# A change to a kernel

A Trainium2 kernel in raw Bass for eight cores. Each change is traced through the code before it is run; then its result is given, and at the end why.

## The inputs

From the reference program:

~~~python
D_MODEL = 1024
BATCH = 8
SEQ = 2048
DEPTH = 2
CTX_LEN = 256
GRID_W = 64
NORM_EPS = 1e-6
N_HEADS = 8
N_KV_HEADS = 2
HEAD_DIM = 64
Q_GROUP = N_HEADS // N_KV_HEADS
Q_WIDTH = N_HEADS * HEAD_DIM
KV_WIDTH = N_KV_HEADS * HEAD_DIM
ROPE_THETA = 10000.0
AXIS_PAIRS = HEAD_DIM // 4
Q_BLOCK = 128
SC_WIDTH = 256
FOURIER_GROUPS = 4
FOURIER_WIDTH = 256
FOURIER_GROUP = FOURIER_WIDTH // FOURIER_GROUPS
POOL_WINDOWS = (2, 4, 8, 16)
POOL_WIDTH = 256
POOL_GROUP = POOL_WIDTH // len(POOL_WINDOWS)
N_BRANCHES = 4
D_FF = 2816
OFF_Q = 0
OFF_K = OFF_Q + Q_WIDTH
OFF_V = OFF_K + KV_WIDTH
OFF_SC = OFF_V + KV_WIDTH
OFF_F = OFF_SC + 3 * SC_WIDTH
OFF_P = OFF_F + FOURIER_WIDTH
OFF_G = OFF_P + POOL_WIDTH
IN_WIDTH = OFF_G + N_BRANCHES * D_MODEL
def setup_inputs(seed: int = 0) -> dict:
    key = jax.random.key(seed)
    ks = jax.random.split(key, 24)
    f32 = jnp.float32
    def nrm(k, shape, scale):
        return jax.random.normal(k, shape, f32) * scale
    L, D = DEPTH, D_MODEL
    return {
        "x": nrm(ks[0], (BATCH, SEQ, D), 1.0),
        "c": nrm(ks[1], (BATCH, D), 1.0),
        "ctx": nrm(ks[2], (BATCH, CTX_LEN, D), 1.0),
        "c_ctx": nrm(ks[3], (D,), 1.0),
        "w_mod": nrm(ks[4], (L, D, 6 * D), 0.5 * D ** -0.5),
        "b_mod": nrm(ks[5], (L, 6 * D), 0.02),
        "norm1": 1.0 + nrm(ks[6], (L, D), 0.02),
        "norm2": 1.0 + nrm(ks[7], (L, D), 0.02),
        "w_in": nrm(ks[8], (L, D, IN_WIDTH), D ** -0.5),
        "conv_sc": nrm(ks[9], (L, 3, SC_WIDTH), 3 ** -0.5),
        "qk_gain": 1.0 + nrm(ks[10], (L, 2, HEAD_DIM), 0.02),
        "pool_mat": nrm(ks[11], (L, len(POOL_WINDOWS), POOL_GROUP, POOL_GROUP), POOL_GROUP ** -0.5),
        "pool_scale": 1.0 + nrm(ks[12], (L, POOL_WIDTH), 0.02),
        "w_br_attn": nrm(ks[13], (L, Q_WIDTH, D), Q_WIDTH ** -0.5),
        "w_br_sc": nrm(ks[14], (L, SC_WIDTH, D), SC_WIDTH ** -0.5),
        "w_br_f": nrm(ks[15], (L, FOURIER_WIDTH, D), FOURIER_WIDTH ** -0.5),
        "w_br_p": nrm(ks[16], (L, POOL_WIDTH, D), POOL_WIDTH ** -0.5),
        "w_out": nrm(ks[17], (L, D, D), D ** -0.5),
        "w_up": nrm(ks[18], (L, D, 2 * D_FF), D ** -0.5),
        "w_conv_ffn": nrm(ks[19], (L, 3, 2 * D_FF), 3 ** -0.5),
        "w_down": nrm(ks[20], (L, D_FF, D), D_FF ** -0.5),
        "final_norm": 1.0 + nrm(ks[21], (D,), 0.02),
    }
~~~

## The kernel

This version passes the check below. Parts that the changes do not touch are left out, as marked.

~~~python
import contextlib
import numpy as np
import ml_dtypes
import concourse.bass as bass
import concourse.mybir as mybir
from concourse.bass_utils import run_bass_kernel_spmd
F32 = mybir.dt.float32
BF16 = mybir.dt.bfloat16
AF = mybir.ActivationFunctionType
ALU = mybir.AluOpType
D = 1024
SEQ = 2048
CTX = 256
NT = SEQ + CTX
DEPTH = 2
DFF = 2816
NFF = 22
# ... lines 18 to 23 stand in the diff
    global _ns
    _off[name] = (_ns, n)
    _ns += n
_alloc("cc", 16)
_alloc("bmod", 2 * 48)
# ... lines 29 to 45 left out
def _win_cols():
    cols = []
# ... lines 48 to 68 left out
def _consts():
# ... lines 70 to 75 left out
    for p in range(128):
        half = (p // 16) % 2
# ... lines 78 to 88 left out
    for wi, w in enumerate((2, 4, 8, 16)):
        left, right = (w - 1) // 2, w // 2
        lo = np.maximum(t - left, 0)
# ... lines 92 to 124 left out
def _prep_shared(inp):
    f = lambda a: np.asarray(a, dtype=np.float32)
    cols = _win_cols()
# ... lines 128 to 139 left out
    sh["wout"] = np.ascontiguousarray(f(inp["w_out"]).reshape(DEPTH, 8, 128, 1024))
    wup = []
    for l in range(DEPTH):
        w = f(inp["w_up"][l])
        a = w[:, :DFF].reshape(D, NFF, 128)
        b = w[:, DFF:].reshape(D, NFF, 128)
        ab = np.concatenate([a, b], axis=2).reshape(D, NFF * 256)
        wup.append(_blk(ab, 256))
    sh["wup"] = np.stack(wup)
    wdn = np.zeros((DEPTH, NGRP, 128, GSZ, 1024), np.float32)
# ... lines 150 to 156 stand in the diff
    sh["rope"] = rope
    sh["dftl"] = dftl
    sh["dftc"] = dftc
    sh["identf"] = np.eye(128, dtype=np.float32)
    return sh
def _smalls(inp, b):
# ... lines 163 to 178 left out
    pm = f(inp["pool_mat"])
# ... lines 180 to 185 left out
TILE_C0 = [0, 256, 768, 1280, 1792]
TILE_W = [256, 512, 512, 512, 512]
Q_BANKS = ((0, 1), (2, 3))
NUM_BANKS, DEN_BANKS = (4, 5), (6, 7)
# ... lines 190 to 197 left out
def segments(l):
    return [(0, CTX), (CTX, SEQ)] if l < DEPTH - 1 else [(CTX, SEQ)]
def att_chunks(l):
    return [(t, j) for t in tiles_of(l) for j in range(4)]
def att_pairs(l):
    out = []
    for ci, (t, j) in enumerate(att_chunks(l)):
        kts = [0, 1] if t == 0 else list(range(2, 18)) + [0, 1]
        for n, kt in enumerate(kts):
            out.append((ci, t, j, kt, n == 0, n == len(kts) - 1))
    return out
def order():
# ... lines 210 to 214 left out
    for l in range(DEPTH):
        full = tiles_of(l)
# ... lines 217 to 223 left out
        for half in range(2):
# ... lines 225 to 252 left out
        left = list(range(24)) if l + 1 < DEPTH else []
        yield ("scores", l, 0)
        for pi, (ci, t, j, kt, first, last) in enumerate(pairs):
            if pi + 1 < len(pairs):
                yield ("scores", l, pi + 1)
            yield ("values", l, pi)
            if left and pi % 10 == 9:
                yield ("mod", l + 1, left.pop(0), Q_BANKS[pi % 2][0])
            if last:
                yield ("attend", l, ci)
        for blk in left:
            yield ("mod", l + 1, blk, None)
        for c in range(8):
            for n, t in enumerate(full):
                for i in range(4):
                    yield ("gate", l, c, t, i)
# ... lines 269 to 285 stand in the diff
        self.step = step
        self.count = 0
class Book:
    def __init__(self):
        self.events = {}
    def tick(self, line, *event):
        line.count += line.step
        self.events[event] = (line, line.count)
        return line.sem, line.step
    def at(self, *event):
        line, count = self.events.get(event, (None, 0))
        return (line.sem if line else None), count
class Ring:
    def __init__(self, n):
        self.n = n
        self.taken = 0
        self.freed = [()] * n
        self.slots = {}
    def reset(self):
        self.taken = 0
        self.freed = [()] * self.n
    def claim(self, key, *freed_by, slot=None):
        if slot is None:
            slot = self.taken % self.n
            self.taken += 1
        before = self.freed[slot]
        self.freed[slot] = freed_by
        self.slots[key] = slot
        return slot, before
    def slot(self, key):
        return self.slots.get(key, 0)
class Waiter:
# ... lines 318 to 320 left out
    def wait_ge(self, sem, count):
        if self.e is None or sem is None or count <= self.seen.get(sem.name, 0):
            return
        self.seen[sem.name] = count
        self.e.wait_ge(sem, count)
class Dry:
    def then_inc(self, sem, step):
        return self
    def matmul(self, *a, **k):
        return self
    def transpose(self, *a, **k):
        return self
    def activation(self, *a, **k):
        return self
    def tensor_tensor(self, *a, **k):
        return self
    def tensor_scalar(self, *a, **k):
        return self
    def scalar_tensor_tensor(self, *a, **k):
        return self
# ... lines 341 to 346 left out
    def dma_start(self, *a, **k):
        return self
def build_nc():
    nc = bass.Bass("TRN2", target_bir_lowering=False)
    def din(name, shape, dt=F32):
        return nc.dram_tensor(name, list(shape), dt, kind="ExternalInput").ap()
# ... lines 353 to 363 left out
    wbr_d = din("wbr", [DEPTH, 8, 128, 10, 128])
    wout_d = din("wout", [DEPTH, 8, 128, 1024])
    wup_d = din("wup", [DEPTH, NFF, 128, 8, 256])
    wdn_d = din("wdn", [DEPTH, NGRP, 128, GSZ, 1024])
    out_d = nc.dram_tensor("out", [SEQ, D], F32, kind="ExternalOutput").ap()
    es = contextlib.ExitStack()
    with es:
        def sb(name, shape, dt):
            return es.enter_context(nc.sbuf_tensor(name, list(shape), dt))
        latT = sb("latT", [128, 8, SEQ], F32)
        cxT = sb("cxT", [128, 8, CTX], F32)
# ... lines 375 to 382 stand in the diff
        modT = sb("modT", [128, DEPTH, 48, 2], F32)
        vecs = sb("vecs", [128, 2, 6, 8], F32)
# ... lines 385 to 395 stand in the diff
            return es.enter_context(nc.semaphore(name))
        const_in = [Line(semaphore(f"const_in{i}"), 16) for i in range(4)]
        x_in = [Line(semaphore(f"x_in{i}"), 16) for i in range(2)]
        weights_in = [Line(semaphore(f"weights_in{i}"), 16) for i in range(4)]
        down_in = [Line(semaphore(f"down_in{i}"), 16) for i in range(2)]
        table_in = [Line(semaphore(f"table_in{i}"), 16) for i in range(3)]
        out_done = [Line(semaphore(f"out_done{i}"), 16) for i in range(2)]
        psum_full = Line(semaphore("psum_full"), 1)
        act_wrote = Line(semaphore("act_wrote"), 1)
        dve_wrote = Line(semaphore("dve_wrote"), 1)
        pool_wrote = Line(semaphore("pool_wrote"), 1)
        lines = const_in + x_in + weights_in + down_in + table_in + out_done
        lines += [psum_full, act_wrote, dve_wrote, pool_wrote]
        book = Book()
        tick, at = book.tick, book.at
        bank = Ring(8)
        weights = Ring(4)
        tables = Ring(3)
        squares = Ring(2)
        ys = Ring(2)
        rstds = Ring(2)
        temps = Ring(2)
        probs = Ring(6)
# ... lines 419 to 425 stand in the diff
        xp = bigf[:, 0:2 * NT].rearrange("p (t c) -> p t c", t=18)
        ones = cbt[:, CB_ONES:CB_ONES + 128]
        bones = cbt[:, CB_BONES:CB_BONES + 128]
# ... lines 429 to 436 stand in the diff
            return slice(TILE_C0[t], TILE_C0[t] + TILE_W[t])
        def x_stage(g):
            return stage[:, (g % 2) * 4096:(g % 2) * 4096 + 4096].rearrange("p (t d) -> p t d", t=4)
        def weight_cols(key, half):
            w = wring[:, weights.slot(key), :].rearrange("p (k c) -> p k c", k=8)
            return w[:, :, half * 128:half * 128 + 128]
        def table(key):
            return mreg[:, tables.slot(key), :].rearrange("p (a b) -> p a b", a=2)
# ... lines 445 to 453 stand in the diff
            return big[:, kk, :] if kk < 8 else pbuf[:, kk - 8, :]
        def column(name, i):
            o = _off[name][0] + i
            return smalls[:, o:o + 1]
        def h_written(l, which, t):
            return ("h_out", l, which, t, 7)
        def tensor_program(e, w):
            def x_in_(g):
# ... lines 462 to 464 left out
                for k in range(8):
# ... lines 466 to 468 left out
                    for n in range(nt):
                        ins = e.transpose(banks[b][:, n * 128:n * 128 + 128],
                                          x_stage(g)[:, n, k * 128:k * 128 + 128], identf[:, :])
                    ins.then_inc(*tick(psum_full, "x_tr", g, k))
            def mod(l, blk, at_bank):
# ... lines 474 to 479 left out
                for half in range(2):
                    for k in range(8):
                        ins = e.matmul(banks[b][:, half * 2:half * 2 + 2], weight_cols(key, half)[:, k, :],
                                       scb[:, k, :], start=k == 0, stop=k == 7)
                ins.then_inc(*tick(psum_full, "mod_mm", l, blk))
            def norm(l, which, t):
# ... lines 486 to 494 left out
            def project(b, key, half, t):
                for k in range(8):
                    ins = e.matmul(banks[b][:, 0:TILE_W[t]], weight_cols(key, half)[:, k, :], hT[:, k, cols(t)],
                                   start=k == 0, stop=k == 7)
                return ins
            def head(l, which, j, t):
                hn = (l, which, j, t)
                W = TILE_W[t]
                key, half = (("win", l, 0), 0) if which == "k" else (("win", l, 6 + j // 2), j % 2)
# ... lines 504 to 522 left out
            def v(l, g):
# ... lines 524 to 530 left out
                for n in range(nt):
                    i = g * 4 + n
                    for k in range(8):
                        ins = e.matmul(banks[b][:, n * 128:n * 128 + 128], hT[:, k, i * 128:i * 128 + 128],
# ... lines 535 to 543 left out
            def xcs_(l, i):
# ... lines 545 to 548 left out
                for k in range(2):
                    ins = e.matmul(banks[b][:, k * 256:k * 256 + 256], big[:, 6 + k, i * 128:i * 128 + 128], bdcs,
# ... lines 551 to 577 left out
            def xp_(l, i):
# ... lines 579 to 584 left out
                for n in range(2):
                    for k in range(8):
                        ins = e.matmul(banks[b][:, n * 256:n * 256 + 256],
# ... lines 588 to 590 left out
            def band(l, ch, i0):
                lo, hi = seg_range(tile_at(i0))
# ... lines 593 to 596 left out
                for n in range(2):
# ... lines 598 to 600 left out
                    for g in range(2):
                        for q, (ii, m) in enumerate(near):
                            o = CB_BAND + ((2 * ch + g) * 5 + m) * 128
                            ins = e.matmul(banks[b][:, (n * 2 + g) * 128:(n * 2 + g) * 128 + 128],
# ... lines 605 to 607 left out
            def pm(l, ch, t):
# ... lines 609 to 616 left out
            def scores(l, pi):
                ci, t, j, kt, first, last = att_pairs(l)[pi]
# ... lines 619 to 627 left out
            def values(l, pi):
                ci, t, j, kt, first, last = att_pairs(l)[pi]
                W = TILE_W[t]
                w.wait_ge(*at("v_out", l, 4))
                for hh in range(2):
                    if first:
                        for b in (NUM_BANKS[hh], DEN_BANKS[hh]):
                            what = "num" if b in NUM_BANKS else "den"
# ... lines 636 to 643 left out
            def gate(l, c, t, i):
# ... lines 645 to 666 left out
                for kk in kks:
                    ins = e.matmul(banks[b][:, 0:W], wb[:, kk, :], branch_in(kk)[:, cols(t)], start=kk == kks[0],
                                   stop=kk == kks[-1])
                ins.then_inc(*tick(psum_full, "branch_mm", l, c, t, i))
            def out(l, c, t):
# ... lines 672 to 675 left out
                for d in range(8):
# ... lines 677 to 679 left out
                    e.matmul(banks[b][:, 0:W], wring[:, weights.slot(key), d * 128:d * 128 + 128],
                             ytp[:, yts.slot((l, c, t)), 0:W], start=True,
                             stop=True).then_inc(*tick(psum_full, "out_mm", l, c, t, d))
            def up(l, j, t):
                key = ("wup", l, j)
                w.wait_ge(*at(*key))
                w.wait_ge(*at(*h_written(l, 1, t)))
                for half in range(2):
                    b, before = bank.claim(("up", l, j, t, half), ("up_out", l, j, t, half))
# ... lines 689 to 708 stand in the diff
                    w.wait_ge(*at(*ev))
                for k in range(8):
                    w.wait_ge(*at("fin_sq", t, k))
                    e.matmul(banks[b][:, :], ones, tb[:, squares.slot(("fin", t, k)), :], start=k == 0,
                             stop=k == 7).then_inc(*tick(psum_full, "fin_sq_mm", t, k))
                for k in range(8):
# ... lines 715 to 718 left out
                    s = temps.slot(("fin", t, k))
                    for n in range(4):
                        ins = e.transpose(banks[b][:, n * 128:n * 128 + 128], tf[:, s, n * 128:n * 128 + 128],
                                          identf[:, :])
                    ins.then_inc(*tick(psum_full, "fin_tr", t, k))
            do = dict(x_in=x_in_, mod=mod, norm=norm, head=head, v=v, f=f, xcs=xcs_, dft=dft, sc=sc, xp=xp_,
                      band=band, pm=pm, scores=scores, values=values, gate=gate, out=out, up=up, down=down, fin=fin)
# ... lines 726 to 728 left out
        def scalar_program(e, w):
            def x_in_(g):
                for k in range(8):
                    w.wait_ge(*at("x_tr", g, k))
                    e.activation(out=resid(g, k), in_=banks[bank.slot(("x", g, k))][:, 0:TILE_W[g]],
                                 func=AF.Identity).then_inc(*tick(act_wrote, "x_out", g, k))
            def cond():
                o = _off["cc"][0]
                w.wait_ge(*at("smalls"))
                e.activation(out=scb[:, :, :].rearrange("p k s -> p (k s)"), in_=smalls[:, o:o + 16],
                             func=AF.Silu).then_inc(*tick(act_wrote, "cond"))
            def norm(l, which, t):
                W = TILE_W[t]
# ... lines 742 to 752 stand in the diff
                    for ev in before:
                        w.wait_ge(*at(*ev))
                    e.activation(out=tb[:, s, 0:W], in_=resid(t, k), func=AF.Square).then_inc(*tick(act_wrote, *key))
# ... lines 756 to 761 stand in the diff
                             bias=epsc[:, 0:1]).then_inc(*tick(act_wrote, "rstd_ln", l, which, t))
                w.wait_ge(*at("rstd_ln", l, which, t))
                e.activation(out=rs[:, s, 0:W], in_=rs[:, s, 0:W], func=AF.Exp,
                             scale=-0.5).then_inc(*tick(act_wrote, "rstd", l, which, t))
            def head(l, which, j, t):
                hn = (l, which, j, t)
                W = TILE_W[t]
                s, before = squares.claim(("head", hn), ("head_ss", hn))
# ... lines 770 to 772 left out
                e.activation(out=tb[:, s, 0:W], in_=banks[bank.slot(("head", hn))][:, 0:W],
                             func=AF.Square).then_inc(*tick(act_wrote, "head_sq", hn))
                s, before = rstds.claim(("head", hn), ("head_out", hn))
# ... lines 776 to 778 left out
                e.activation(out=rs[:, s, 0:W], in_=banks[bank.slot(("head_ss", hn))][:, 0:W], func=AF.Ln,
                             bias=epsc[:, 0:1]).then_inc(*tick(act_wrote, "head_ln", hn))
                w.wait_ge(*at("head_ln", hn))
                e.activation(out=rs[:, s, 0:W], in_=rs[:, s, 0:W], func=AF.Exp,
                             scale=-0.5).then_inc(*tick(act_wrote, "head_rstd", hn))
            def v(l, g):
# ... lines 785 to 791 stand in the diff
            def f(l, half, t):
                w.wait_ge(*at("f_mm", l, half, t))
                e.activation(out=big[:, 6 + half, cols(t)], in_=banks[bank.slot(("f", l, half, t))][:, 0:TILE_W[t]],
                             func=AF.Identity).then_inc(*tick(act_wrote, "f_out", l, half, t))
            def xcs_(l, i):
                w.wait_ge(*at("xcs_mm", l, i))
                e.activation(out=xcs[:, i, :, :, :].rearrange("p k s c -> p (k s c)"),
                             in_=banks[bank.slot(("xcs", l, i))][:, :],
                             func=AF.Identity).then_inc(*tick(act_wrote, "xcs_out", l, i))
            def dft(l, t):
                w.wait_ge(*at("dft_mm", l, t, seg_range(t)[1] - 1))
                for k in range(2):
                    e.activation(out=big[:, 6 + k, cols(t)], in_=banks[bank.slot(("dft", l, t, k))][:, 0:TILE_W[t]],
                                 func=AF.Identity).then_inc(*tick(act_wrote, "dft_out", l, t, k))
            def sc(l, ci, t):
# ... lines 807 to 809 left out
                e.activation(out=big[:, ci % 3, cols(t)], in_=banks[bank.slot(("sc", l, ci, t))][:, 0:TILE_W[t]],
                             func=AF.Identity).then_inc(*tick(act_wrote, "sc_out", l, ci, t))
            def xp_(l, i):
                w.wait_ge(*at("xp_mm", l, i))
                w.wait_ge(*at("sc_done", l, 1))
                e.activation(out=xp[:, i:i + 2, :].rearrange("p t c -> p (t c)"), in_=banks[bank.slot(("xp", l, i))][:, :],
                             func=AF.Identity).then_inc(*tick(act_wrote, "xp_out", l, i))
            def band(l, ch, i0):
# ... lines 818 to 820 left out
                e.activation(out=dst[0:64], in_=src[0:64, :, 0, :],
                             func=AF.Identity).then_inc(*tick(act_wrote, "band_lo", l, ch, i0))
            def pm(l, ch, t):
                w.wait_ge(*at("pm_mm", l, ch, t))
                e.activation(out=pbuf[:, ch, cols(t)], in_=banks[bank.slot(("pm", l, ch, t))][:, 0:TILE_W[t]],
                             func=AF.Identity,
                             scale=column("pscale", l * 2 + ch)).then_inc(*tick(act_wrote, "pm_out", l, ch, t))
            def values(l, pi):
                ci, t, j, kt, first, last = att_pairs(l)[pi]
                W = TILE_W[t]
                for hh in range(2):
# ... lines 832 to 835 left out
                    e.activation(out=prob((l, pi, hh))[:, 0:W], in_=banks[Q_BANKS[pi % 2][hh]][:, 0:W], func=AF.Exp,
                                 scale=0.125).then_inc(*tick(act_wrote, "exp", l, pi, hh))
            def attend(l, ci):
# ... lines 839 to 841 left out
                e.activation(out=rs[64:128, accs.slot((l, ci)), 0:W], in_=banks[NUM_BANKS[1]][64:128, 0:W],
                             func=AF.Identity).then_inc(*tick(act_wrote, "num_out", l, ci, 1))
                w.wait_ge(*at("den_out", l, ci, 0))
                e.activation(out=tf[64:128, temps.slot((l, ci)), 0:W], in_=banks[DEN_BANKS[1]][64:128, 0:W],
                             func=AF.Identity).then_inc(*tick(act_wrote, "den_out", l, ci, 1))
            def gate(l, c, t, i):
                W = TILE_W[t]
                key = (l, c, t, i)
                s, before = gates.claim(key, ("gated", *key))
                for ev in before:
                    w.wait_ge(*at(*ev))
                w.wait_ge(*at("gate_mm", *key))
                e.activation(out=tb[:, s, 0:W], in_=banks[bank.slot(("gate", *key))][:, 0:W],
# ... lines 855 to 872 stand in the diff
                    s, before = squares.claim(("fin", t, k), ("fin_sq_mm", t, k))
                    for ev in before:
# ... lines 875 to 880 stand in the diff
                w.wait_ge(*at("fin_sq_mm", t, 7))
                e.activation(out=rs[:, s, :], in_=banks[bank.slot(("fin", t))][:, :], func=AF.Ln,
                             bias=epsc[:, 0:1]).then_inc(*tick(act_wrote, "fin_ln", t))
                w.wait_ge(*at("fin_ln", t))
                e.activation(out=rs[:, s, :], in_=rs[:, s, :], func=AF.Exp,
                             scale=-0.5).then_inc(*tick(act_wrote, "fin_rstd", t))
                if t > 2:
                    w.wait_ge(*at("out_dma", t - 2))
                for k in range(8):
                    w.wait_ge(*at("fin_tr", t, k))
                    e.activation(out=x_stage(t - 1)[:, :, k * 128:k * 128 + 128],
# ... lines 892 to 898 stand in the diff
        def vector_program(e, w):
            e.memset(epsc[:, :], EPS).then_inc(*tick(dve_wrote, "eps"))
            def mod(l, blk, at_bank):
                w.wait_ge(*at("mod_mm", l, blk))
                w.wait_ge(*at("smalls"))
                b = banks[bank.slot(("mod", l, blk))]
                e.tensor_scalar(modT[:, l, blk * 2, :], b[:, 0:2], column("bmod", l * 48 + blk * 2), None, ALU.add)
                e.tensor_scalar(modT[:, l, blk * 2 + 1, :], b[:, 2:4], column("bmod", l * 48 + blk * 2 + 1), None,
                                ALU.add).then_inc(*tick(dve_wrote, "mod_out", l, blk))
            def vecs_(l):
                w.wait_ge(*at("mod_out", l, 23))
                if l:
                    w.wait_ge(*at("down_add", l - 1, NGRP - 1, 4, 7))
                for s in range(2):
                    for half, name in ((0, "norm1"), (1, "norm2")):
                        j0 = half * 3
                        o = _off[name][0] + l * 8
                        e.scalar_tensor_tensor(vecs[:, s, j0, :], modT[:, l, (j0 + 1) * 8:(j0 + 2) * 8, s], 1.0,
                                               smalls[:, o:o + 8], ALU.add, ALU.mult)
                        e.tensor_copy(vecs[:, s, j0 + 1, :], modT[:, l, j0 * 8:(j0 + 1) * 8, s])
                        ins = e.tensor_copy(vecs[:, s, j0 + 2, :], modT[:, l, (j0 + 2) * 8:(j0 + 3) * 8, s])
                ins.then_inc(*tick(dve_wrote, "vecs", l))
            def norm(l, which, t):
                W = TILE_W[t]
                s, j0 = int(t == 0), which * 3
                w.wait_ge(*at("vecs", l))
                w.wait_ge(*at("rstd", l, which, t))
                if which:
# ... lines 927 to 932 stand in the diff
                    for ev in before:
                        w.wait_ge(*at(*ev))
                    e.scalar_tensor_tensor(tf[:, n, 0:W], resid(t, k), vecs[:, s, j0, k:k + 1], r, ALU.mult,
                                           ALU.mult).then_inc(*tick(dve_wrote, "h_t", l, which, t, k))
                    w.wait_ge(*at("h_t", l, which, t, k))
                    e.tensor_scalar(hT[:, k, cols(t)], tf[:, n, 0:W], vecs[:, s, j0 + 1, k:k + 1], None,
                                    ALU.add).then_inc(*tick(dve_wrote, "h_out", l, which, t, k))
            def head(l, which, j, t):
                hn = (l, which, j, t)
                W = TILE_W[t]
                s, before = ys.claim(hn, ("head_rot", hn) if t else ("head_copy", hn), ("head_cos", hn) if t else ("head_copy", hn))
# ... lines 944 to 948 left out
                e.tensor_scalar(y, b[:, 0:W], column("qkg", l * 2 + (which == "k")), None,
                                ALU.mult).then_inc(*tick(dve_wrote, "head_y", hn))
# ... lines 951 to 955 left out
                if t:
                    rope = table(("rope", hn))
                    w.wait_ge(*at("rope", hn))
                    e.tensor_tensor(t1, y, rope[:, 0, 0:W], ALU.mult).then_inc(*tick(dve_wrote, "head_cos", hn))
# ... lines 960 to 964 left out
                    e.tensor_tensor(tf[:, m, 0:W], b[:, 0:W], rope[:, 1, 0:W],
                                    ALU.mult).then_inc(*tick(dve_wrote, "head_sin", hn))
                    w.wait_ge(*at("head_sum", hn))
                else:
                    e.tensor_copy(t1, y).then_inc(*tick(dve_wrote, "head_copy", hn))
# ... lines 970 to 975 left out
            def sc_conv(l, j):
                lo = segments(l)[0][0]
# ... lines 978 to 986 left out
            def conv3(dst, src, name, o, key):
                n = src.shape[-1]
                e.tensor_scalar(dst, src, column(name, o + 1), None,
                                ALU.mult).then_inc(*tick(dve_wrote, "conv_0", key))
                w.wait_ge(*at("conv_0", key))
                e.scalar_tensor_tensor(dst[:, 1:n], src[:, 0:n - 1], column(name, o), dst[:, 1:n], ALU.mult,
                                       ALU.add).then_inc(*tick(dve_wrote, "conv_1", key))
                w.wait_ge(*at("conv_1", key))
                return e.scalar_tensor_tensor(dst[:, 0:n - 1], src[:, 1:n], column(name, o + 2), dst[:, 0:n - 1],
                                              ALU.mult, ALU.add).then_inc(*tick(dve_wrote, "conv_2", key))
            def band(l, ch, i0):
# ... lines 998 to 1001 left out
            def attend(l, ci):
# ... lines 1003 to 1010 left out
                w.wait_ge(*at("values", l, att_pairs(l).index((ci, t, j, 1, False, True)), 1))
                e.tensor_copy(rs[0:64, n, 0:W],
                              banks[NUM_BANKS[0]][0:64, 0:W]).then_inc(*tick(dve_wrote, "num_out", l, ci, 0))
                e.tensor_copy(tf[0:64, m, 0:W],
                              banks[DEN_BANKS[0]][0:64, 0:W]).then_inc(*tick(dve_wrote, "den_out", l, ci, 0))
                w.wait_ge(*at("den_out", l, ci, 0))
                w.wait_ge(*at("den_out", l, ci, 1))
                e.reciprocal(tf[:, m, 0:W], tf[:, m, 0:W]).then_inc(*tick(dve_wrote, "den_inv", l, ci))
            def gate(l, c, t, i):
# ... lines 1020 to 1022 left out
                w.wait_ge(*at("branch_mm", *key))
# ... lines 1024 to 1028 left out
                else:
                    n, before = temps.claim(("gate", key), ("y_add", *key) if i < 3 else ("yt", l, c, t))
                    dst = tf[:, n, 0:W]
                for ev in before:
                    w.wait_ge(*at(*ev))
                e.tensor_tensor(dst, b[:, 0:W], g, ALU.mult).then_inc(*tick(dve_wrote, "gated", *key))
            def out(l, c, t):
                W = TILE_W[t]
                for d in range(8):
                    w.wait_ge(*at("out_mm", l, c, t, d))
                    if c:
                        w.wait_ge(*at("out_add", l, c - 1, t, d))
                    r = resid(t, d)
# ... lines 1042 to 1080 stand in the diff
                        w.wait_ge(*at(*ev))
                    e.scalar_tensor_tensor(tf[:, n, :], resid(t, k), column("fnorm", k),
# ... lines 1083 to 1089 stand in the diff
        def pool_program(e, w):
            def load(key, dst_of, src):
                s, before = weights.claim(key, *load_freed[key[0]](*key[1:]))
                for ev in before:
                    w.wait_ge(*at(*ev))
# ... lines 1095 to 1139 left out
            def attend(l, ci):
# ... lines 1141 to 1145 left out
                e.tensor_tensor(num, num, tf[:, temps.slot((l, ci)), 0:W],
                                ALU.mult).then_inc(*tick(pool_wrote, "att_mul", l, ci))
                w.wait_ge(*at("att_mul", l, ci))
                e.tensor_copy(big[:, j, cols(t)], num).then_inc(*tick(pool_wrote, "attended", l, ci))
            def gate(l, c, t, i):
# ... lines 1151 to 1157 left out
                if i:
# ... lines 1159 to 1161 left out
                    if i < 3:
                        if i == 2:
                            w.wait_ge(*at("y_add", l, c, t, 1))
                        e.tensor_tensor(acc, acc, part, ALU.add).then_inc(*tick(pool_wrote, "y_add", *key))
                    else:
                        w.wait_ge(*at("y_add", l, c, t, 2))
                        n, before = yts.claim((l, c, t), ("out_mm", l, c, t, 7))
                        for ev in before:
                            w.wait_ge(*at(*ev))
                        e.tensor_tensor(ytp[:, n, 0:W], acc, part,
# ... lines 1172 to 1186 stand in the diff
                if kind in do:
                    do[kind](*args)
        def sync_program(e, w):
            e.dma_start(out=cbt[:, :], in_=cb_d[:, :]).then_inc(*tick(const_in[0], "cb"))
# ... lines 1191 to 1199 left out
            def claim_table(key, freed_by):
                s, before = tables.claim(key, freed_by)
                for ev in before:
                    w.wait_ge(*at(*ev))
                return table_in[s]
            def head(l, which, j, t):
# ... lines 1206 to 1212 stand in the diff
                lo, hi = seg_range(t)
                for i in range(lo, hi):
                    key = ("dft", l, t, i)
                    line = claim_table(key, ("dft_mm", l, t, i))
# ... lines 1217 to 1220 left out
            def fin(t):
# ... lines 1222 to 1237 left out
        with nc.Block() as block:
            @block.sync
            def _(e):
                sync_program(e, Waiter(e))
            @block.tensor
            def _(e):
                tensor_program(e, Waiter(e))
            @block.scalar
            def _(e):
                scalar_program(e, Waiter(e))
            @block.vector
            def _(e):
                vector_program(e, Waiter(e))
            @block.gpsimd
            def _(e):
# ... lines 1253 to 1269 left out
~~~

## The check

Each version is built for the chip and then run in the instruction-level simulator with its race detector on. The run must end, and the outputs must be finite and agree with the reference within bounds. A version can fail by a data race, a semaphore race, a deadlock, NaN or inf, wrong values, a read of memory that it has not written, or a refusal by the build. The simulator fills memory that was never written with NaN and refuses most reads of bytes that still belong to an earlier tile.

## Change 1, to the kernel above

~~~diff
--- before.py
+++ after.py
@@ -18,6 +18,8 @@
 EPS = 1e-6
 GSZ = 4
 NGRP = 6
+GROUPS = [range(0, 3), range(3, 6), range(6, 10), range(10, 14), range(14, 18), range(18, 22)]
+GROUP_OF = [g for g, js in enumerate(GROUPS) for _ in js]
 _off = {}
 _ns = 0
 def _alloc(name, n):
@@ -150,7 +152,8 @@
     for l in range(DEPTH):
         w = f(inp["w_down"][l]).reshape(NFF, 128, 1024)
         for j in range(NFF):
-            wdn[l, j // GSZ, :, j % GSZ, :] = w[j]
+            g = GROUP_OF[j]
+            wdn[l, g, :, j - GROUPS[g][0], :] = w[j]
     sh["wdn"] = wdn
     cb, rope, dftl, dftc = _consts()
     sh["cb"] = cb
@@ -269,17 +272,36 @@
                 if n:
                     yield ("out", l, c, full[n - 1])
             yield ("out", l, c, full[-1])
-        for t in full:
-            yield ("norm", l, 1, t)
-        for g in range(NGRP):
-            for j in range(g * GSZ, min(NFF, g * GSZ + GSZ)):
-                for t in full:
-                    yield ("up", l, j, t)
-                yield ("ffn_conv", l, j)
-            for t in full:
-                yield ("down", l, g, t)
+        for step in ffn_order(l, full):
+            yield step
     for t in range(1, 5):
         yield ("fin", t)
+def ffn_order(l, full):
+    for t in full[:2]:
+        yield ("norm", l, 1, t)
+    later = list(full[2:])
+    behind = None
+    pieces, done = [], 0
+    for g, js in enumerate(GROUPS):
+        tiles = [(j, t) for j in js for t in full]
+        begun = 3
+        for n, (j, t) in enumerate(tiles):
+            yield ("up", l, j, t)
+            if later:
+                yield ("norm", l, 1, later.pop(0))
+            if behind:
+                yield ("conv", l) + behind
+            behind = (j, t)
+            if n >= begun:
+                upto = -(-len(pieces) * (n + 1 - begun) // (len(tiles) - begun))
+                for piece in pieces[done:upto]:
+                    yield ("down", l, g - 1) + piece
+                done = max(done, upto)
+        pieces, done = [(t, d) for t in full for d in range(8)], 0
+    yield ("conv", l) + behind
+    yield ("conv", l, None, None)
+    for piece in pieces:
+        yield ("down", l, NGRP - 1) + piece
 class Line:
     def __init__(self, sem, step):
         self.sem = sem
@@ -375,8 +397,9 @@
         hT = sb("hT", [128, 8, NT], BF16)
         big = sb("big", [128, 8, NT], BF16)
         pbuf = sb("pbuf", [128, 2, NT], BF16)
-        KT = sb("KT", [128, NT], BF16)
-        Vt = sb("Vt", [128, 18, 128], BF16)
+        kv = sb("kv", [128, 2 * NT], BF16)
+        KT = kv[:, 0:NT]
+        Vt = kv[:, NT:2 * NT].rearrange("p (t c) -> p t c", t=18)
         cbt = sb("cbt", [128, NCB], BF16)
         identf = sb("identf_sb", [128, 128], F32)
         smalls = sb("smalls_sb", [128, NS], F32)
@@ -385,11 +408,13 @@
         bdpm = sb("bdpm_bf", [128, 2, 128], BF16)
         scb = sb("scb", [128, 8, 2], BF16)
         wring = sb("ring", [128, 4, 2048], BF16)
-        tf = sb("tf", [128, 2, 512], F32)
-        rs = sb("rs", [128, 2, 512], F32)
+        tmp = sb("tmp", [128, 4, 512], F32)
+        tf = tmp[:, 0:2, :]
+        rs = tmp[:, 2:4, :]
         tb = sb("tb", [128, 2, 512], BF16)
-        mreg = sb("mreg", [128, 3, 1024], BF16)
-        ytp = sb("ytp", [128, 2, 512], BF16)
+        scratch = sb("scratch", [128, 4096], BF16)
+        mreg = scratch[:, 0:3072].rearrange("p (s c) -> p s c", s=3)
+        ytp = scratch[:, 3072:4096].rearrange("p (s c) -> p s c", s=2)
         epsc = sb("epsc", [128, 1], F32)
         banks = [es.enter_context(nc.psum_tensor(f"ps{i}", [128, 512], F32)) for i in range(8)]
         def semaphore(name):
@@ -419,7 +444,8 @@
         gates = squares
         accs = Ring(2)
         yts = Ring(2)
-        rings = [bank, weights, tables, squares, ys, rstds, temps, probs, accs, yts]
+        conv_ring = Ring(3)
+        rings = [bank, weights, tables, squares, ys, rstds, temps, probs, accs, yts, conv_ring]
         bigf = big[:, :, :].rearrange("p a b -> p (a b)")
         stage = bigf.bitcast(F32)
         xcs = bigf[:, 0:4 * NT].rearrange("p (t k s c) -> p t k s c", t=18, k=2, s=2)
@@ -429,8 +455,7 @@
         rot = cbt[:, CB_ROT:CB_ROT + 128]
         one1 = cbt[:, CB_ONE:CB_ONE + 128]
         bdcs = cbt[:, CB_BDCS:CB_BDCS + 256]
-        conv_a = KT[:, :]
-        conv_b = Vt[:, :, :].rearrange("p t c -> p (t c)")
+        convs = tmp[:, 0:3, :].rearrange("p a b -> p (a b)").bitcast(BF16).rearrange("p (s h c) -> p s h c", s=3, h=2)
         def resid(t, k):
             return cxT[:, k, :] if t == 0 else latT[:, k, 512 * (t - 1):512 * t]
         def cols(t):
@@ -445,9 +470,16 @@
         def prob(key):
             s = probs.slot(key)
             return mreg[:, s // 2, (s % 2) * 512:(s % 2) * 512 + 512]
-        def down_w(l, g):
-            s = (l * NGRP + g) % 2
-            return big[:, 4 + 2 * s:6 + 2 * s, :].rearrange("p a b -> p (a b)")[:, 0:GSZ * 1024]
+        def down_w(g):
+            return (kv if g % 2 == 0 else scratch)[:, 0:GSZ * 1024]
+        def act_chunk(j):
+            g = GROUP_OF[j]
+            return big[:, 4 * (g % 2) + j - GROUPS[g][0], :]
+        def conv_tile(key, half):
+            l, j, t = key
+            if j == 0:
+                return big[:, 3 + 4 * half, cols(t)]
+            return convs[:, conv_ring.slot(key), half, 0:TILE_W[t]]
         def head_dst(l, which, j, t):
             return KT[:, cols(t)] if which == "k" else big[:, j, cols(t)]
         def branch_in(kk):
@@ -689,20 +721,19 @@
                     for ev in before:
                         w.wait_ge(*at(*ev))
                     project(b, key, half, t).then_inc(*tick(psum_full, "up_mm", l, j, t, half))
-            def down(l, g, t):
-                W = TILE_W[t]
-                njj = min(GSZ, NFF - g * GSZ)
+            def down(l, g, t, d):
+                W = TILE_W[t]
+                js = GROUPS[g]
                 w.wait_ge(*at("wdn", l, g))
-                w.wait_ge(*at("act_out", l, g * GSZ + njj - 1))
-                wt = down_w(l, g).rearrange("p (j c) -> p j c", j=GSZ)
-                for d in range(8):
-                    b, before = bank.claim(("down", l, g, t, d), ("down_add", l, g, t, d))
-                    for ev in before:
-                        w.wait_ge(*at(*ev))
-                    for jj in range(njj):
-                        ins = e.matmul(banks[b][:, 0:W], wt[:, jj, d * 128:d * 128 + 128], big[:, jj, cols(t)],
-                                       start=jj == 0, stop=jj == njj - 1)
-                    ins.then_inc(*tick(psum_full, "down_mm", l, g, t, d))
+                w.wait_ge(*at("act_out", l, js[-1], t))
+                wt = down_w(g).rearrange("p (j c) -> p j c", j=GSZ)
+                b, before = bank.claim(("down", l, g, t, d), ("down_add", l, g, t, d))
+                for ev in before:
+                    w.wait_ge(*at(*ev))
+                for n, j in enumerate(js):
+                    ins = e.matmul(banks[b][:, 0:W], wt[:, n, d * 128:d * 128 + 128], act_chunk(j)[:, cols(t)],
+                                   start=n == 0, stop=j == js[-1])
+                ins.then_inc(*tick(psum_full, "down_mm", l, g, t, d))
             def fin(t):
                 b, before = bank.claim(("fin", t), ("fin_ln", t))
                 for ev in before:
@@ -742,11 +773,9 @@
                 if which:
                     w.wait_ge(*at("out_add", l, 7, t, 7))
                 elif l:
-                    w.wait_ge(*at("down_add", l - 1, NGRP - 1, t, 7)) if t else None
+                    w.wait_ge(*at("down_add", l - 1, NGRP - 1, t, 7))
                 else:
                     w.wait_ge(*at("x_out", t, 7))
-                if l and not which and t == 0:
-                    w.wait_ge(*at("down_add", l - 1, NGRP - 1, 0, 7))
                 for k in range(8):
                     key = ("sq", l, which, t, k)
                     s, before = squares.claim(key, ("sq_mm", l, which, t, k))
@@ -756,6 +785,8 @@
                 s, before = rstds.claim(("norm", l, which, t), ("h_t", l, which, t, 7))
                 for ev in before:
                     w.wait_ge(*at(*ev))
+                if l and not which:
+                    w.wait_ge(*at("act_out", l - 1, NFF - 1, 4))
                 w.wait_ge(*at("sq_mm", l, which, t, 7))
                 w.wait_ge(*at("eps"))
                 e.activation(out=rs[:, s, 0:W], in_=banks[bank.slot(("norm", l, which, t))][:, 0:W], func=AF.Ln,
@@ -785,7 +816,7 @@
                 nt = 4 if g < 4 else 2
                 w.wait_ge(*at("v_mm", l, g))
                 if l:
-                    w.wait_ge(*at("act_out", l - 1, NFF - 1))
+                    w.wait_ge(*at("down_mm", l - 1, NGRP - 2, 4, 7))
                 e.activation(out=Vt[:, g * 4:g * 4 + nt, :],
                              in_=banks[bank.slot(("v", l, g))][:, 0:nt * 128].rearrange("p (t c) -> p t c", t=nt),
                              func=AF.Identity).then_inc(*tick(act_wrote, "v_out", l, g))
@@ -855,18 +886,35 @@
                              func=AF.Sigmoid).then_inc(*tick(act_wrote, "gate_sig", *key))
             def up(l, j, t):
                 if j:
-                    w.wait_ge(*at("ca_done", l, j - 1))
-                    w.wait_ge(*at("cb_done", l, j - 1))
+                    w.wait_ge(*at("conv_done", l, j - 1, t))
+                    if 0 < t < 4:
+                        w.wait_ge(*at("conv_done", l, j - 1, t + 1))
                 for half in range(2):
                     w.wait_ge(*at("up_mm", l, j, t, half))
                     e.activation(out=pbuf[:, half, cols(t)],
                                  in_=banks[bank.slot(("up", l, j, t, half))][:, 0:TILE_W[t]],
                                  func=AF.Identity).then_inc(*tick(act_wrote, "up_out", l, j, t, half))
-            def ffn_conv(l, j):
-                lo = segments(l)[0][0]
-                w.wait_ge(*at("ca_done", l, j))
-                e.activation(out=conv_a[:, lo:NT], in_=conv_a[:, lo:NT],
-                             func=AF.Silu).then_inc(*tick(act_wrote, "silu", l, j))
+            silu_left = []
+            def conv(l, j, t):
+                if j is not None:
+                    W = TILE_W[t]
+                    if j:
+                        s, before = conv_ring.claim((l, j, t), ("act_out", l, j, t))
+                        for ev in before:
+                            w.wait_ge(*at(*ev))
+                        w.wait_ge(*at(*h_written(l, 1, 4)))
+                    for half in range(2):
+                        w.wait_ge(*at("up_out", l, j, t, half))
+                        e.activation(out=conv_tile((l, j, t), half), in_=pbuf[:, half, cols(t)], func=AF.Identity,
+                                     scale=column("wcf", (l * 44 + 22 * half + j) * 3 + 1)
+                                     ).then_inc(*tick(act_wrote, "conv_mid", l, j, t, half))
+                if silu_left:
+                    key = silu_left.pop()
+                    ca = conv_tile(key, 0)
+                    w.wait_ge(*at("conv_a", *key))
+                    e.activation(out=ca, in_=ca, func=AF.Silu).then_inc(*tick(act_wrote, "silu", *key))
+                if j is not None:
+                    silu_left.append((l, j, t))
             def fin(t):
                 w.wait_ge(*at("down_add", DEPTH - 1, NGRP - 1, t, 7))
                 for k in range(8):
@@ -875,6 +923,7 @@
                         w.wait_ge(*at(*ev))
                     e.activation(out=tb[:, s, :], in_=resid(t, k),
                                  func=AF.Square).then_inc(*tick(act_wrote, "fin_sq", t, k))
+                w.wait_ge(*at("act_out", DEPTH - 1, NFF - 1, 4))
                 s, before = rstds.claim(("fin", t), ("fin_t", t, 7))
                 for ev in before:
                     w.wait_ge(*at(*ev))
@@ -892,7 +941,7 @@
                                  in_=banks[bank.slot(("fin_tr", t, k))][:, :].rearrange("p (s d) -> p s d", s=4),
                                  func=AF.Identity).then_inc(*tick(act_wrote, "fin_out", t, k))
             do = dict(x_in=x_in_, cond=cond, norm=norm, head=head, v=v, f=f, xcs=xcs_, dft=dft, sc=sc, xp=xp_,
-                      band=band, pm=pm, values=values, attend=attend, gate=gate, up=up, ffn_conv=ffn_conv, fin=fin)
+                      band=band, pm=pm, values=values, attend=attend, gate=gate, up=up, conv=conv, fin=fin)
             for kind, *args in order():
                 if kind in do:
                     do[kind](*args)
@@ -927,6 +976,7 @@
                     w.wait_ge(*at("gate_mm", l, 7, t, 3))
                 elif l:
                     w.wait_ge(*at("up_mm", l - 1, NFF - 1, t, 1))
+                    w.wait_ge(*at("act_out", l - 1, NFF - 1, 4))
                 r = rs[:, rstds.slot(("norm", l, which, t)), 0:W]
                 for k in range(8):
                     n, before = temps.claim(("norm", l, which, t, k), ("h_out", l, which, t, k))
@@ -1042,39 +1092,49 @@
                     e.scalar_tensor_tensor(r, banks[bank.slot(("out", l, c, t, d))][:, 0:W],
                                            vecs[:, int(t == 0), 2, d:d + 1], r, ALU.mult,
                                            ALU.add).then_inc(*tick(dve_wrote, "out_add", l, c, t, d))
-            def ffn_conv(l, j):
-                segs = segments(l)
-                lo = segs[0][0]
-                w.wait_ge(*at("up_out", l, j, 4, 1))
-                if j == 0:
-                    w.wait_ge(*at("values", l, len(att_pairs(l)) - 1, 1))
-                else:
-                    w.wait_ge(*at("act_out", l, j - 1))
-                for c0, n in segs:
-                    ins = conv3(conv_a[:, c0:c0 + n], pbuf[:, 0, c0:c0 + n], "wcf", (l * 44 + j) * 3,
-                                ("fa", l, j, c0))
-                book.events[("ca_done", l, j)] = book.events[("conv_2", ("fa", l, j, CTX))]
-                for c0, n in segs:
-                    conv3(conv_b[:, c0:c0 + n], pbuf[:, 1, c0:c0 + n], "wcf", (l * 44 + 22 + j) * 3,
-                          ("fb", l, j, c0))
-                book.events[("cb_done", l, j)] = book.events[("conv_2", ("fb", l, j, CTX))]
-                w.wait_ge(*at("cb_done", l, j))
-                w.wait_ge(*at("silu", l, j))
-                if j >= GSZ:
-                    w.wait_ge(*at("down_mm", l, j // GSZ - 1, 4, 7))
-                e.tensor_tensor(big[:, j % GSZ, lo:NT], conv_a[:, lo:NT], conv_b[:, lo:NT],
-                                ALU.mult).then_inc(*tick(dve_wrote, "act_out", l, j))
-            def down(l, g, t):
-                W = TILE_W[t]
-                for d in range(8):
-                    w.wait_ge(*at("down_mm", l, g, t, d))
-                    w.wait_ge(*at("down_add", l, g - 1, t, d) if g else at("out_add", l, 7, t, d))
-                    r = resid(t, d)
-                    e.scalar_tensor_tensor(r, banks[bank.slot(("down", l, g, t, d))][:, 0:W],
-                                           vecs[:, int(t == 0), 5, d:d + 1], r, ALU.mult,
-                                           ALU.add).then_inc(*tick(dve_wrote, "down_add", l, g, t, d))
+            act_left = []
+            def conv(l, j, t):
+                if j is not None:
+                    W, c0 = TILE_W[t], TILE_C0[t]
+                    left = int(t > 1)
+                    right = int(0 < t < 4)
+                    for half in range(2):
+                        u = pbuf[:, half, :]
+                        c = conv_tile((l, j, t), half)
+                        o = (l * 44 + 22 * half + j) * 3
+                        w.wait_ge(*at("conv_mid", l, j, t, half))
+                        e.scalar_tensor_tensor(c[:, 1 - left:W], u[:, c0 - left:c0 + W - 1] if left else u[:, c0:c0 + W - 1],
+                                               column("wcf", o), c[:, 1 - left:W], ALU.mult,
+                                               ALU.add).then_inc(*tick(dve_wrote, "conv_1", l, j, t, half))
+                        w.wait_ge(*at("conv_1", l, j, t, half))
+                        if right:
+                            w.wait_ge(*at("up_out", l, j, t + 1, half))
+                        what = ("conv_a", "conv_done")[half]
+                        e.scalar_tensor_tensor(c[:, 0:W - 1 + right], u[:, c0 + 1:c0 + W + right],
+                                               column("wcf", o + 2), c[:, 0:W - 1 + right], ALU.mult,
+                                               ALU.add).then_inc(*tick(dve_wrote, what, l, j, t))
+                if act_left:
+                    key = act_left.pop()
+                    kl, kj, kt = key
+                    w.wait_ge(*at("conv_done", *key))
+                    w.wait_ge(*at("silu", *key))
+                    if GROUP_OF[kj] > 1:
+                        w.wait_ge(*at("down_mm", kl, GROUP_OF[kj] - 2, 4, 7))
+                    e.tensor_tensor(act_chunk(kj)[:, cols(kt)], conv_tile(key, 0), conv_tile(key, 1),
+                                    ALU.mult).then_inc(*tick(dve_wrote, "act_out", *key))
+                if j is not None:
+                    act_left.append((l, j, t))
+            def down(l, g, t, d):
+                W = TILE_W[t]
+                w.wait_ge(*at("down_mm", l, g, t, d))
+                w.wait_ge(*at("down_add", l, g - 1, t, d) if g else at("out_add", l, 7, t, d))
+                r = resid(t, d)
+                e.scalar_tensor_tensor(r, banks[bank.slot(("down", l, g, t, d))][:, 0:W],
+                                       vecs[:, int(t == 0), 5, d:d + 1], r, ALU.mult,
+                                       ALU.add).then_inc(*tick(dve_wrote, "down_add", l, g, t, d))
             def fin(t):
                 w.wait_ge(*at("fin_rstd", t))
+                w.wait_ge(*at("act_out", DEPTH - 1, NFF - 1, 4))
                 for k in range(8):
                     n, before = temps.claim(("fin", t, k), ("fin_tr", t, k))
                     for ev in before:
@@ -1083,7 +1143,7 @@
                                            rs[:, rstds.slot(("fin", t)), :], ALU.mult,
                                            ALU.mult).then_inc(*tick(dve_wrote, "fin_t", t, k))
             do = dict(mod=mod, vecs=vecs_, norm=norm, head=head, sc_conv=sc_conv, band=band, attend=attend, gate=gate,
-                      out=out, ffn_conv=ffn_conv, down=down, fin=fin)
+                      out=out, conv=conv, down=down, fin=fin)
             for kind, *args in order():
                 if kind in do:
                     do[kind](*args)
@@ -1172,15 +1232,14 @@
                                         ALU.add).then_inc(*tick(pool_wrote, "yt", l, c, t))
             def up(l, j, t):
                 if t == tiles_of(l)[0]:
-                    if j % GSZ == 0:
-                        g = j // GSZ
-                        s = (l * NGRP + g) % 2
+                    g = GROUP_OF[j]
+                    if j == GROUPS[g][0]:
                         if g > 1:
                             w.wait_ge(*at("down_mm", l, g - 2, 4, 7))
                         else:
-                            w.wait_ge(*at("branch_mm", l, 7, 4, 3))
-                        e.dma_start(out=down_w(l, g),
-                                    in_=wdn_d[l, g].rearrange("p j c -> p (j c)")).then_inc(*tick(down_in[s], "wdn", l, g))
+                            w.wait_ge(*at("out_mm", l, 7, 4, 7))
+                        e.dma_start(out=down_w(g), in_=wdn_d[l, g].rearrange("p j c -> p (j c)")
+                                    ).then_inc(*tick(down_in[g % 2], "wdn", l, g))
                     load(("wup", l, j), full_block, wup_d[l, j].rearrange("p k c -> p (k c)"))
             do = dict(mod=mod, vecs=vecs_, head=head, f=f, sc=sc, xp=xp_, attend=attend, gate=gate, up=up)
             for kind, *args in order():
@@ -1206,7 +1265,7 @@
                 hn = (l, which, j, t)
                 if t:
                     if l and which == "k" and t == 1:
-                        w.wait_ge(*at("values", l - 1, len(att_pairs(l - 1)) - 1, 1))
+                        w.wait_ge(*at("down_mm", l - 1, NGRP - 1, 4, 7))
                     line = claim_table(("rope", hn), ("head_sin", hn))
                     e.dma_start(out=table(("rope", hn)), in_=rope_d[t - 1]).then_inc(*tick(line, "rope", hn))
             def dft(l, t):
~~~

### Trace

1. Hunks in order.
   - GROUPS/GROUP_OF: new j-to-group map, sizes 3,3,4,4,4,4.
   - wdn packing follows that map.
   - order(): the FFN moves to `ffn_order`, with late norms, a conv lagging one tile, and down pieces spread over the next group.
   - KT and Vt become views of `kv`; tf and rs of `tmp`; mreg and ytp of `scratch`.
   - `conv_ring` (3 slots) and `convs` are added; conv_a and conv_b go.
   - down_w moves from big to kv/scratch; act_chunk alternates big 0..3 and 4..7.
   - PE down is per (t,d).
   - ACT norm, v, up, conv and fin: new waits, and conv replaces ffn_conv.
   - DVE norm, conv, down and fin likewise.
   - Pool up: down weights load at a group start. Sync head: the rope wait moves.

2. Shapes. 3+3+4·4 = 22 and there are 6 groups, as NGRP. `j - GROUPS[g][0]` reaches at most 3, below GSZ = 4; groups of 3 leave a zero row that `for n, j in enumerate(js)` never multiplies. kv has 4608 columns and scratch 4096, so `[:, 0:GSZ * 1024]` fits both. `tmp[:, 0:3, :]` is 1536 fp32 = 3072 bf16 = 3·2·512, matching the rearrange. Space: KT 4608 + Vt 4608 bytes = kv 9216; tf+rs = tmp 8192; mreg 6144 + ytp 2048 = scratch 8192. There is no growth.

3. Order, layer 0, full = 0..4. Norms 0 and 1 come first. n=0: up(0,0), norm 2. n=1: up(0,1), norm 3, conv(0,0). n=2: up(0,2), norm 4, conv(0,1). Then up(0,3) and up(0,4) follow their norms. Layer 1, full = 1..4: norms 3 and 4 come at n=0 and n=1, before up(0,3) at n=2. Every up finds its h_out issued earlier.

4. Down spread. For group 1 the tiles number 15 and pieces 40; at n=14, upto = ceil(40·12/12) = 40, so all pieces leave within the next group. The last group drains after `("conv", l, None, None)`. Does a piece wait on an act not yet issued? In group g, n=0 carries conv(prev,4), which emits act(prev,3), and n=1 emits act(prev,4); pieces start at n=3. Layer 1 has the same lag. No backward wait appears.

5. conv arithmetic. ACT writes `scale=column(... * 3 + 1)` times the centre. t=1: left=0, so c[1:512] takes u[256:767]. t=2: left=1, c[0:512] takes u[767:1279]. right for t=1..3 takes u[c0+1:c0+W+1]; t=4 stops at c[0:511]. t=0 has neither neighbour. This is conv3 per segment, 0:256 and 256:2304, with weights o and o+2 as before.

6. pbuf hazards. Column block t of j is read by conv t, by conv t+1 (left) and by conv t-1 (right). up(j,t) waits `conv_done` of (j-1,t) and, for 0<t<4, of (j-1,t+1). For t=4, conv_done(j-1,4) follows conv 3 on the same DVE count. For t=0 only itself reads. The half-0 reads precede half 1's tick. The right-hand read waits `up_out` of t+1; the left-hand one precedes conv_mid in ACT's count. All are ordered.

7. Can this cycle? up(j,3) on ACT waits conv_done(j-1,4). ACT's conv(j-1,4) stands between up(j,0) and up(j,1) in layer 0, and between up(j,1) and up(j,2) in layer 1. DVE's conv(j-1,4) then pops act(j-1,3), which needs silu(j-1,3), issued in that same ACT conv. silu(t-1) needs conv_a(t-1), needing up_out(t), issued earlier. Every wait points backwards in order().

8. conv_ring. Claim n waits act_out of n-3, emitted in DVE conv n-2, whose silu is in ACT conv n-2. Three slots suffice. The ring is in `rings`, and DVE reads slots by key. silu_left and act_left hold one entry, and the None step empties both. The silu is in place after conv_a; act_out waits both conv_done and silu, so no same-engine read goes unguarded.

9. convs over tf and rs[0]. The riskiest aliasing: late norms of group 0 still use tf and rs while j=0 convolves. But j=0 goes to `big[:, 3 + 4 * half, cols(t)]`, and j>0 waits `h_written(l, 1, 4)`, the last DVE use of tf, after every h_t read of rs. Pool's reads of tf/rs in gate precede yt, out_mm, out_add and so that norm. On the way out, ACT's Ln into rs waits `act_out` (l-1, 21, 4) in norm and fin, and DVE waits it before tf. Both directions close.

10. big 3 and 7 for j=0. Earlier readers are branch_mm; conv_mid waits up_out, hence up_mm, and the Trainium skill's TensorE page says matmuls complete in program order. Groups 0 and 1 use big 0..2 and 4..6. First reuse of big 3 is j=9, of big 7 j=13, on DVE, after waiting down_mm of g-2, itself behind act_out of j=2 or j=5, later than all j=0 reads. Disjoint in time.

11. Act chunks against down reads. Group g≥2 waits `down_mm` (g-2,4,7), the last piece. Groups 0 and 1 come behind up_mm, after all branch_mm. PE waits act_out(js[-1],t), whose DVE count covers the earlier js of that tile.

12. Down weights. kv (g=0) and scratch (g=1) load after `out_mm` (l,7,4,7), the last out in order: scores, values, prob and table reads and ytp reads are behind it on PE, and the rope reads by DVE feed those. Later groups wait down_mm(g-2,4,7). down_in[g%2] is incremented for g+2 only after PE has waited for g, so full 16-steps separate; the DMA page asks for exactly one semaphore per in-flight slot.

13. Next layer's kv and scratch. v_out waits down_mm(l-1,4,4,7), last reader of kv. KT and y writes follow head matmuls, later on PE. The rope DMA waits down_mm(l-1,5,4,7), last reader of scratch. Is it the first table claim of the layer? Lines 217 to 223 are left out; the printed wait sits on k, t=1, and dft depends on xcs after f. Nothing printed contradicts it.

14. Residuals. vecs(l) waits down_add(l-1,5,4,7), the final piece. The norm wait for t=0 is now `down_add` (l-1,5,0,7), which ffn_order emits in layer 0. down_add group 0 comes after all norms, whose squares were consumed before h_t on DVE.

15. Legality. scale as a [128,1] fp32 pointer is already used in pm. Both SBUF inputs start at partition 0. bf16 shifts by one element keep the 2-byte alignment that the Trainium skill's SBUF page requires. Whether an omitted line still names conv_a or the old act_out key cannot be seen (sc_conv's body is left out); a missing key would drop a wait silently.

16. Weighing. No printed line yields a fault. The riskiest new access is the bf16 convs view over tf and rs[0], closed on entry by `w.wait_ge(*at(*h_written(l, 1, 4)))` and on exit by the act_out(NFF-1, 4) waits in norm and fin. Remaining doubt lies in the omitted lines. The forecast is a pass.

Verdict before the run: it passes the check (chance of passing: 86 in 100).

### Result

The version passed the check. It also gave the right result on a Trainium2 chip.

## Why change 1 passed

A near version deadlocked:

~~~text
DeadlockException: Deadlock detected!
simulate(): machine quiescent with 5 timeline(s) still parked — deadlock:
  Core 0: ACT waits for DVE, DVE waits for ACT.
  Core 0: ACT is stuck at I-22672 (EventSemaphore, just before kernel.py:903): dve_wrote (Sem119) is 863 and must be >= 883. DVE I-29500 (TensorScalarPtr, kernel.py:1102) would add 1, but comes 1 instruction after I-29499, where DVE is stuck; 2155 more instructions would add to it.
[cut]
~~~

From that version to this one (the hunks that bear on the fault; 2 others are left out):

~~~diff
--- before.py
+++ after.py
@@ -476,4 +476,9 @@
             g = GROUP_OF[j]
             return big[:, 4 * (g % 2) + j - GROUPS[g][0], :]
+        def conv_tile(key, half):
+            l, j, t = key
+            if j == 0:
+                return big[:, 3 + 4 * half, cols(t)]
+            return convs[:, conv_ring.slot(key), half, 0:TILE_W[t]]
         def head_dst(l, which, j, t):
             return KT[:, cols(t)] if which == "k" else big[:, j, cols(t)]
@@ -894,17 +899,17 @@
                 if j is not None:
                     W = TILE_W[t]
-                    s, before = conv_ring.claim((l, j, t), ("act_out", l, j, t))
-                    for ev in before:
-                        w.wait_ge(*at(*ev))
-                    if j == 0:
+                    if j:
+                        s, before = conv_ring.claim((l, j, t), ("act_out", l, j, t))
+                        for ev in before:
+                            w.wait_ge(*at(*ev))
                         w.wait_ge(*at(*h_written(l, 1, 4)))
                     for half in range(2):
                         w.wait_ge(*at("up_out", l, j, t, half))
-                        e.activation(out=convs[:, s, half, 0:W], in_=pbuf[:, half, cols(t)], func=AF.Identity,
+                        e.activation(out=conv_tile((l, j, t), half), in_=pbuf[:, half, cols(t)], func=AF.Identity,
                                      scale=column("wcf", (l * 44 + 22 * half + j) * 3 + 1)
                                      ).then_inc(*tick(act_wrote, "conv_mid", l, j, t, half))
                 if silu_left:
                     key = silu_left.pop()
-                    ca = convs[:, conv_ring.slot(key), 0, 0:TILE_W[key[2]]]
+                    ca = conv_tile(key, 0)
                     w.wait_ge(*at("conv_a", *key))
                     e.activation(out=ca, in_=ca, func=AF.Silu).then_inc(*tick(act_wrote, "silu", *key))
~~~

The delicate place is the three `convs` slots, which are views of `tmp[:, 0:3, :]`, that is both `tf` buffers and `rs[0]`, while `ffn_order` still runs late norms that use them. Two things keep this right. `conv_tile` sends j == 0 to `big[:, 3 + 4 * half, cols(t)]`. For j > 0, ACT waits `h_written(l, 1, 4)`.

The near version put every j in `convs` and made that wait at `if j == 0:`. In layer 0, ACT's program order is norm 3, conv (0,0), up (0,2), norm 4. Conv (0,0) thus waits for h_out of tile 4, whose `rstd` ACT produces only later.

DVE stops, by the counts, at the `conv_mid` wait of that same conv; the message says that it waits for ACT, one instruction before a TensorScalarPtr. The numbers fit: after norm 3 `dve_wrote` is 863, conv (0,0) would add 4 and norm 4 would add 16, giving 883.

The deciding rule comes from the code: each engine follows its own stream in `order()`, so a wait may name only what that order can produce first. In layer 0 of the passing version the first j = 1 conv comes at n = 6, after norm 4 at n = 2.

The trace in hindsight. The forecast was right. Step 9 decided it: j = 0 goes to `big`, and j > 0 waits for h_out of tile 4. Step 3 had the order that matters: conv (0,0) before norm 4. Step 7's cycle check covered up, conv and silu but did not count this wait against norm 4; its "Every wait points backwards" is true here, though not shown for it. Steps 13 and 15 rested on left-out lines: the first table claim of a layer, and stale names such as the old act_out key. The pass shows that neither breaks this check, and the correct chip run agrees.

To carry over. When a reordering interleaves the producers of a buffer with new users that alias it, place each new wait in the waiting engine's own order and check that this engine's work towards the awaited event comes earlier.
